# A change to a kernel

A Trainium2 kernel in Tile for eight cores. Each change is traced through the code before it is run; then its result is given, and at the end why.

## The inputs

From the reference program:

~~~python
D_MODEL = 1024
BATCH = 1
SEQ = 1024
DEPTH = 1
D_PLE = 256
RWKV_WIDTH = D_MODEL // 2
HEAD_SIZE = 64
N_HEADS = RWKV_WIDTH // HEAD_SIZE
POOL_WIDTH = D_MODEL - RWKV_WIDTH
POOL_WINDOWS = (2, 4, 8, 16)
N_POOL_GROUPS = len(POOL_WINDOWS)
POOL_GROUP = POOL_WIDTH // N_POOL_GROUPS
DECAY_LORA = 64
AAA_LORA = 64
GATE_LORA = 128
RWKV_SPLITS = (RWKV_WIDTH, 2 * RWKV_WIDTH, 3 * RWKV_WIDTH, 3 * RWKV_WIDTH + DECAY_LORA, 3 * RWKV_WIDTH + DECAY_LORA + AAA_LORA)
RWKV_IN = 3 * RWKV_WIDTH + DECAY_LORA + AAA_LORA + GATE_LORA
IN_WIDTH = RWKV_IN + POOL_WIDTH
D_FF = -(-8 * D_MODEL // (3 * 256)) * 256
ALPHA = (2.0 * DEPTH) ** 0.25
BETA = (8.0 * DEPTH) ** -0.25
LN_EPS = 1e-5
GN_EPS = 1e-5 * HEAD_SIZE
kernel_name = 'hybrid_rwkv7_pool_deepnorm'
~~~

The reference program's inputs, by name, type and shape, before any split over the cores:

~~~text
x: bfloat16 [1, 1024, 1024]
p: bfloat16 [1, 1, 1024, 256]
ln_in_g: bfloat16 [1024]
ln_in_b: bfloat16 [1024]
w_in: bfloat16 [1, 1024, 2304]
mu_shift: bfloat16 [1, 1792]
w0: bfloat16 [1, 512]
wl_up: bfloat16 [1, 64, 512]
a0: bfloat16 [1, 512]
al_up: bfloat16 [1, 64, 512]
gl_up: bfloat16 [1, 128, 512]
k_k: bfloat16 [1, 512]
k_a: bfloat16 [1, 512]
r_k: bfloat16 [1, 8, 64]
lnx_g: bfloat16 [1, 512]
lnx_b: bfloat16 [1, 512]
pool_w: bfloat16 [1, 4, 128, 128]
pool_scale: bfloat16 [1, 512]
w_out: bfloat16 [1, 1024, 1024]
ln1_g: bfloat16 [1, 1024]
ln1_b: bfloat16 [1, 1024]
ffn_gate: bfloat16 [1, 1024, 2816]
ffn_up: bfloat16 [1, 1024, 2816]
ffn_down: bfloat16 [1, 2816, 1024]
pl_proj: bfloat16 [1, 256, 1024]
pl_gate: bfloat16 [1, 1024, 1024]
ln2_g: bfloat16 [1, 1024]
ln2_b: bfloat16 [1, 1024]
~~~

## The kernel

This version passes the check below. Parts that the changes do not touch are left out, as marked.

~~~python
import ml_dtypes
import numpy as np
import concourse.bass as bass
from concourse import mybir
from concourse.kernels.custom_comms.mesh import tile_mesh_alltoall_device
from concourse.libnrt import PhysicalAddress, get_dma_mask_from_physical, logical_to_physical_core_id
from contextlib import ExitStack
AF = mybir.ActivationFunctionType
OP = mybir.AluOpType
BF = mybir.dt.bfloat16
F32 = mybir.dt.float32
ALL = ("core_a", "core_b", "hbm")
GROUPS = [list(range(8))]
CDEC = float(np.exp(-0.5))
ALPHA = float(2.0 ** 0.25)
LN_EPS = 1e-5
GN_EPS = 1e-5 * 64
NFF = 22
LEVELS = (2, 4, 8, 16, 32)
WIDE = ("ident", "rst", "up_s", "up_i", "cen", "ones")
HALF = ("id64", "us64", "u1", "l2", "l4", "l8", "l16", "l32")
KO = (0, 4, 1, 5, 2, 6, 3, 7)
# ... lines 23 to 43 left out
    def upper(b):
        return ((s // (2 * b)) == (t // (2 * b))) & ((t // b) % 2 == 1) & ((s // b) % 2 == 0)
# ... lines 46 to 71 left out
def kernel(tc, ins, outs):
    nc = tc.nc
    out = outs[0]
    V, A, G, PE, SP = nc.vector, nc.scalar, nc.gpsimd, nc.tensor, nc.sync
# ... lines 76 to 79 left out
    NT = tab.shape[1]
# ... lines 81 to 84 left out
    def cm(h, j):
        return (j // 2) * 4 + h * 2 + (j % 2)
    with ExitStack() as top:
# ... lines 88 to 92 left out
        masks = cp.tile([128, NT], BF, name="masks")
        wz = cp.tile([128, 512], BF, name="wz")
        V.memset(wz[:], 0.5)
        def warm(n, t):
            for _ in range(n):
                PE.matmul(t, lhsT=wz[:, 0:128], rhs=wz[:], start=True, stop=True)
        def mk(n):
            if n in WIDE:
                o = WIDE.index(n) * 128
                return masks[:, o:o + 128]
            o = len(WIDE) * 128 + HALF.index(n) * 64
            return masks[:, o:o + 64]
        ident = mk("ident")
        A.preload_act_table_set("natural_log_exp_and_others")
        xo = f1.tile([128, 1024], BF, name="xo")
        SP.dma_start(out=xo[:, 0:512], in_=ins["x"][0, :, 0:512])
        A.dma_start(out=xo[:, 512:1024], in_=ins["x"][0, :, 512:1024])
        vrA = f1.tile([18, 128], BF, name="vrA")
        A.dma_start(out=vrA[0:8, :], in_=ins["ln_in_g"].rearrange("(k p) -> k p", p=128))
        A.dma_start(out=vrA[8:16, :], in_=ins["ln_in_b"].rearrange("(k p) -> k p", p=128))
        G.dma_start(out=masks[:, 0:256], in_=tab_d[:, 0:256])
        G.dma_start(out=masks[:, 256:NT], in_=tab_d[:, 256:NT])
        wsl = f1.tile([128, 8, 448], BF, name="wsl")
# ... lines 116 to 120 left out
        mub = f1.tile([128, 2, 64], BF, name="mub")
        for i_, o_ in ((0, 512), (1, 0)):
            SP.dma_start(out=mub[:, i_, :], in_=ins["mu_shift"][0:1, bass.ds(pid * 64 + o_, 64)].to_broadcast([128, 64]))
        wsh = f1.tile([128, 2, 8, 64], BF, name="wsh")
        vrB = f1.tile([10, 128], BF, name="vrB")
        vrC = fa.tile([20, 128], BF, name="vrC")
        def dup(r, n):
            return vrB[r:r + n, :].rearrange("j (h c) -> j h c", h=2)
        A.dma_start(out=vrA[16:18, :], in_=ins["mu_shift"][0, 1536:1792].rearrange("(j c) -> j c", j=2))
        wal = cp.tile([128, 64], BF, name="wal")
        G.dma_start(out=wal[0:64, :], in_=ins["wl_up"][0])
        G.dma_start(out=wal[64:128, :], in_=ins["al_up"][0])
        for r, nm in ((2, "w0"), (3, "a0"), (4, "k_k")):
            G.dma_start(out=dup(r, 1), in_=ins[nm][0:1, :].unsqueeze(1).to_broadcast([1, 2, 64]))
        G.dma_start(out=dup(5, 1), in_=ins["k_a"][0:1, :].unsqueeze(1).to_broadcast([1, 2, 64]))
        G.dma_start(out=dup(6, 1), in_=ins["r_k"][0, 0:1, :].unsqueeze(1).to_broadcast([1, 2, 64]))
# ... lines 137 to 142 left out
        glt = cp.tile([128, 64], BF, name="glt")
        lgx = cp.tile([128, 64], BF, name="lgx")
        lbx = cp.tile([128, 64], BF, name="lbx")
        bandt = cp.tile([128, 4, 128], BF, name="bandt")
        edget = cp.tile([128, 2, 4, 16], BF, name="edget")
        vecA = cp.tile([128, 18], F32, name="vecA")
        derl = cp.tile([128, 2], F32, name="derl")
        vec = cp.tile([128, 30], F32, name="vec")
        der = cp.tile([128, 16], F32, name="der")
        ybT = cp.tile([128, 4, 128], BF, name="ybT")
        ycat = cp.tile([128, 8, 64], BF, name="ycat")
        ysend = cp.tile([128, 8, 64], BF, name="ysend")
        pin = cp.tile([128, 256], BF, name="pin")
        plp = cp.tile([128, 2, 1024], BF, name="plp")
        hTo = cp.tile([128, 8, 130], BF, name="hTo")
        G.memset(hTo[:, :, 0:2], 0.0)
        hTa = cp.tile([128, 8, 128], BF, name="hTa")
        zs = cp.tile([128, 3, 2, 256], BF, name="zs")
        lgg = cp.tile([128, 8, 64], BF, name="lgg")
        bvg = cp.tile([128, 8, 64], BF, name="bvg")
        epsg = cp.tile([128, 1], F32, name="epsg")
        V.memset(epsg[:], GN_EPS)
        epsl = cp.tile([128, 1], F32, name="epsl")
        V.memset(epsl[:], LN_EPS)
        ln15 = cp.tile([128, 1], F32, name="ln15")
        V.memset(ln15[:], 15.0 * float(np.log(2.0)))
        rst = fa.tile([128, 4, 128], BF, name="rst")
        G.tensor_copy(out=rst[:], in_=mk("rst").unsqueeze(1).to_broadcast([128, 4, 128]))
        def ln_stats(halves, pool, tagp):
            st = pool.tile([128, 2, 6], F32, name=tagp + "st")
            mv = pool.tile([128, 2], F32, name=tagp + "mv")
            rs = pool.tile([128, 1], F32, name=tagp + "rs")
            nb = pool.tile([128, 1], F32, name=tagp + "nb")
            for q in range(2):
                V.bn_stats(out=st[:, q, :], in_=halves[q])
            V.bn_aggr(out=mv[:], in_=st[:])
            A.activation(rs[:], mv[:, 1:2], AF.Ln, bias=epsl[:])
            A.activation(rs[:], rs[:], AF.Exp, scale=-0.5)
            V.scalar_tensor_tensor(out=nb[:], in0=mv[:, 0:1], scalar=-1.0, in1=rs[:], op0=OP.mult, op1=OP.mult)
            return rs, nb
        def transpose_affine(src, dst, vv, gi, bi, ks, split, o=0):
            tps = [[bank([128, 2, 128], BF, "tps") for _ in range(2)] for _ in range(2)]
            at = {}
# ... lines 186 to 197 left out
        hTe = [f1.tile([128, 8, 4, 130], BF, name="hTe%d" % i) for i in range(2)]
        lsend = f1.tile([128, 2, 130], BF, name="lsend")
        lg = fa.tile([128, 8, 2, 130], BF, name="lg")
        pm = top.enter_context(tc.psum_pool(name="pm", bufs=1))
        def bank(shape, dt=F32, nm="b"):
            return pm.tile(shape, dt, name=nm, tag="ps", bufs=6)
        def bank2(shape, dt=F32, nm="c"):
            return pm.tile(shape, dt, name=nm, tag="psq", bufs=2)
        UN = {"k": (256, 8), "r": (320, 7), "v": (384, 9)}
        zp = {n: bank([128, 2, 256], F32, "z" + n) for n in UN}
        ACTE, PEE, DVEE = mybir.EngineType.Activation, mybir.EngineType.PE, mybir.EngineType.DVE
        zwarm = zp["v"][:].rearrange("p a b -> p (a b)")
        with tc.manual_schedule(engines={ACTE, PEE, DVEE}):
# ... lines 211 to 216 left out
            xh = f1.tile([128, 1024], BF, name="xh")
# ... lines 218 to 224 left out
            t1l = f1.tile([128, 2, 128], F32, name="t1l")
# ... lines 226 to 237 left out
        PLE = mybir.EngineType.Pool
# ... lines 239 to 248 left out
        wout = wp.tile([128, 8, 1024], BF, name="wout", offset=0)
        gate = [wp.tile([128, 8, 1408], BF, name="gate%d" % i, offset=16384 + i * 22528) for i in range(2)]
        up = [wp.tile([128, 8, 1408], BF, name="up0", offset=16384 + 45056)]
        wu = wp.tile([128, 8, 512], BF, name="wu", offset=16384 + 67584)
        seed = hTe[1][0:1, 0, 0, 2:3]
        G.tensor_copy(out=wu[0:1, 0, 0:1], in_=seed)
        hTl = cp.tile([128, 8, 32], BF, name="hTl")
        G.tensor_copy(out=wout[0:1, 0, 0:1], in_=seed)
        G.tensor_copy(out=gate[0][0:1, 0, :].rearrange("p (q c) -> p q c", q=2)[:, :, 0], in_=hTe[1][0:1, 0, 0, 2:4])
        G.tensor_copy(out=up[0][0:1, 0, :].rearrange("p (q c) -> p q c", q=2)[:, :, 0], in_=hTe[1][0:1, 0, 0, 2:4])
        poolw = cp.tile([128, 4, 128], BF, name="poolw")
        G.tensor_copy(out=poolw[0:1, 0, 0:1], in_=seed)
        G.tensor_copy(out=glt[0:1, 0:1], in_=seed)
        G.tensor_copy(out=lgx[0:1, 0:1], in_=seed)
        G.tensor_copy(out=lbx[0:1, 0:1], in_=seed)
        G.tensor_copy(out=bandt[0:1, 0, 0:1], in_=seed)
        G.tensor_copy(out=edget[0:1, 0, 0, 0:1], in_=seed)
        G.tensor_copy(out=pin[0:1, 0:1], in_=seed)
        G.tensor_copy(out=plp[0:1, 0, 0:1], in_=seed)
        SP.dma_start(out=wu[:], in_=winv[:, :, 1792:2304])
        def halo(piece):
            V.tensor_copy(out=hTe[piece][:, 1:8, :, 1], in_=hTe[piece][:, 0:7, :, 129])
        def zmm(n, piece):
            col = UN[n][0]
            taps = 1 if n == "v" else 2
            for tap in range(taps):
                for k in range(4):
                    kk_ = piece * 4 + k
                    lt = wsl[:, kk_, col:col + 64] if tap == 0 else wsh[:, 0 if n == "k" else 1, kk_, :]
                    for q in range(2):
                        for h in range(2):
                            c0 = q * 4 + h * 2
                            PE.matmul(zp[n][64 * h:64 * h + 64, q, :], lhsT=lt, rhs=hTe[piece][:, c0:c0 + 2, k, 2 - tap:130 - tap], start=(piece == 0 and tap == 0 and k == 0 and q == 0), stop=(piece == 1 and tap == taps - 1 and k == 3 and q == 1))
        E32 = ("thw", "cs", "nrm", "csm")
        def ta(shape, dt, nm):
            if nm in ("sq", "rn", "rk"):
                return fa.tile(shape, dt, name=nm, tag="e16", bufs=2)
            if nm in E32:
                return fa.tile(shape, dt, name=nm, tag="e32", bufs=4)
            return fa.tile(shape, dt, name=nm)
        twd = ta([64, 8, 128], BF, "twd")
        psw = bank([128, 2, 256], F32, "psw")
        psa = bank([128, 2, 256], F32, "psa")
        thw = ta([128, 512], F32, "thw")
        tha = ta([128, 512], BF, "tha")
# ... lines 294 to 308 left out
        ane = ta([128, 512], BF, "ane")
        aq = ta([128, 4, 2, 128], BF, "aq")
        bn = ta([128, 4, 128], BF, "bn")
        k2 = ta([128, 512], BF, "k2")
# ... lines 313 to 316 left out
        def c4(t):
            return t[:].rearrange("p (a b) -> p a b", a=4)
        t1s = {}
        t2s = {}
        def shift_b(n):
            vi = UN[n][1]
            ps = zp[n]
            t1s[n] = t1 = fa.tile([128, 2, 256], F32, name="t1", tag="t1", bufs=1)
            t2s[n] = t_ = fa.tile([128, 2, 256], BF, name="t2", tag="t2", bufs=1)
            G.memset(t_[0:64, 0, 0:1], 0.0)
            A.activation(t1[:], ps[:], AF.Identity, scale=der[:, vi:vi + 1])
            A.activation(t_[:, :, 1:256], ps[:, :, 0:255], AF.Identity, scale=vec[:, vi:vi + 1])
            A.activation(t_[64:128, :, 0], ps[0:64, :, 255], AF.Identity, scale=vec[0:64, vi:vi + 1])
            A.activation(t_[0:64, 1, 0:1], ps[64:128, 0, 255:256], AF.Identity, scale=vec[64:128, vi:vi + 1])
        R2 = (slice(0, 64), slice(64, 128))
        def half(n, k):
            return mk(n).unsqueeze(1).to_broadcast([128, k, 64])
        LTd = ta([128, 8, 64], BF, "LTd")
        LTo = ta([64, 8, 64], BF, "LTo")
        U = fa.tile([128, 8, 64], BF, name="U", tag="U", bufs=2)
        M = fa.tile([128, 8, 64], BF, name="M", tag="M", bufs=2)
        bks = {}
        def bscores(jp):
            bks[jp] = bk = [bank([128, 2, 128]) for _ in range(2)]
            for m in range(2):
                for h in range(2):
                    j = jp * 2 + m
                    hs = R2[h]
                    PE.matmul(bk[h][0:64, m, 0:128], lhsT=bn[hs, j, 0:64], rhs=aq[hs, j, 0, :], start=True, stop=True)
                    PE.matmul(bk[h][64:128, m, 0:64], lhsT=bn[hs, j, 64:128], rhs=aq[hs, j, 0, 64:128], start=True, stop=True)
        def bevac(jp):
            gs = slice(jp * 4, jp * 4 + 4)
            for h in range(2):
                c0 = cm(h, jp * 2)
                V.tensor_tensor(out=LTd[:, c0:c0 + 2, :], in0=bks[jp][h][:, :, 0:64], in1=half("us64", 2), op=OP.mult)
            V.tensor_tensor(out=LTd[:, gs, :], in0=LTd[:, gs, :], in1=half("id64", 4), op=OP.add)
            V.tensor_tensor(out=U[:, gs, :], in0=LTd[:, gs, :], in1=half("u1", 4), op=OP.mult)
            ps = bank2([128, 4, 64])
            for i in range(4):
                for r in R2:
                    PE.matmul(ps[r, i, :], lhsT=U[r, jp * 4 + i, :], rhs=mk("id64")[r, :], start=True, stop=True)
            A.copy(M[:, gs, :], ps[:])
        uT = cp.tile([128, 2, 512], BF, name="uT")
        ups = {}
        def umm(ks):
            if 0 in ks:
                ups[0] = bank2([128, 512], F32, "ups")
            for k in ks:
                PE.matmul(ups[0][:], lhsT=hTo[:, k, 2:130], rhs=wu[:, k, :], start=(k == 0), stop=(k == 7))
        def uhalo():
            ups[1] = bank([128, 512], F32, "uph")
            for a in range(2):
                for j in range(4):
                    PE.matmul(ups[1][32 * j:32 * j + 32, :], lhsT=hTl[:, 2 * j + a, :], rhs=wu[:, 2 * j + a, :], start=(a == 0), stop=(a == 1), tile_position=(0, 32 * j))
        with tc.manual_schedule(engines={ACTE, PEE, DVEE}):
            def vrows(r_, n_, o_):
                vps = bank2([128, 32], BF, "vps2")
                PE.transpose(vps[:, 0:n_], r_[:], ident[0:n_, 0:n_])
                V.tensor_copy(out=vec[:, o_:o_ + n_], in_=vps[:, 0:n_])
            halo(0)
            zmm("k", 0)
            vrows(vrB, 10, 0)
            zmm("r", 0)
            V.tensor_scalar(out=der[:, 0:10], in0=vec[:, 0:10], scalar1=-1.0, scalar2=1.0, op0=OP.mult, op1=OP.add)
            V.tensor_scalar(out=der[:, 2:4], in0=vec[:, 2:4], scalar1=0.5, scalar2=None, op0=OP.mult)
            V.tensor_scalar(out=der[:, 4:5], in0=vec[:, 5:6], scalar1=0.5, scalar2=None, op0=OP.mult)
            V.tensor_scalar(out=der[:, 5:6], in0=vec[:, 5:6], scalar1=-0.5, scalar2=1.0, op0=OP.mult, op1=OP.add)
            V.tensor_tensor(out=lg[:, 1:8, :, 0], in0=lg[:, 1:8, :, 0], in1=lg[:, 0:7, :, 129], op=OP.add)
            A.activation(twd[:], lg[0:64, :, 0, 0:128], AF.Tanh)
            A.activation(sgd[:], lg[:, :, 1, 0:128], AF.Tanh, scale=0.5)
            for q in range(2):
                for h in range(2):
                    c0 = q * 4 + h * 2
                    PE.matmul(psa[64 * h:64 * h + 64, q, :], lhsT=wal[64:128, :], rhs=lg[64:128, c0:c0 + 2, 0, 0:128], start=True, stop=True)
            for q in range(2):
                for h in range(2):
# ... lines 393 to 417 left out
            QS = (slice(0, 256), slice(256, 512))
# ... lines 419 to 452 left out
        G.tensor_tensor(out=aq[:, :, 1, :], in0=rz.rearrange("p (a b) -> p a b", a=4), in1=eqx[:, :, 1:129], op=OP.mult)
        G.tensor_tensor(out=kt[:], in0=c4(k2), in1=ek[:], op=OP.mult)
        def shift_g(n):
            u = list(UN).index(n)
            G.tensor_tensor(out=zs[:, u], in0=t1s[n][:], in1=t2s[n][:], op=OP.add)
        bc = {}
        def bc_load(nm, pool, **kw):
            t = pool.tile([128, 1024], BF, name="bc_" + nm, **kw)
            SP.dma_start(out=t[:], in_=ins[nm][0].unsqueeze(0).to_broadcast([128, 1024]))
            bc[nm] = t
        gv = ins["ffn_gate"][0].rearrange("(k p) c -> p k c", p=128)
        uv = ins["ffn_up"][0].rearrange("(k p) c -> p k c", p=128)
        def w_load(wt, src, q):
            SP.dma_start(out=wt[q // 2][:, :, (q % 2) * 704:(q % 2) * 704 + 704], in_=src[:, :, q * 704:q * 704 + 704])
# ... lines 467 to 481 left out
        def t2(shape, dt, nm):
            return f2.tile(shape, dt, name=nm)
# ... lines 484 to 488 left out
        vcen = t2([128, 8, 64], BF, "vcen")
        ktok = t2([128, 8, 64], BF, "ktok")
        btok = t2([128, 8, 64], BF, "btok")
        ga = t2([128, 8, 2, 64], BF, "ga")
# ... lines 493 to 496 left out
        bh = ta([128, 4, 128], BF, "bh")
# ... lines 498 to 501 left out
        dF = fa.tile([64, 8, 64], F32, name="dF", tag="e32", bufs=4)
        G.tensor_tensor(out=dF[:], in0=ident[0:64, 0:64].unsqueeze(1).to_broadcast([64, 8, 64]), in1=f64[:].unsqueeze(2).to_broadcast([64, 8, 64]), op=OP.mult)
        def level(M, U, b, f1_, f2_, f3_, fpe):
            last = b == 32
            X = fa.tile([128, 8, 64], BF, name="X", tag="X", bufs=2)
            M2 = fa.tile([128, 8, 64], BF, name="M2", tag="M", bufs=2)
            U2 = U6 if last else fa.tile([128, 8, 64], BF, name="U2", tag="U", bufs=2)
            for g in range(2):
                gs = slice(g * 4, g * 4 + 4)
                ps = bank([128, 4, 64])
                for i in range(4):
                    for r in R2:
                        PE.matmul(ps[r, i, :], lhsT=LTd[r, g * 4 + i, :], rhs=M[r, g * 4 + i, :], start=True, stop=True)
                V.tensor_tensor(out=X[:, gs, :], in0=ps[:], in1=half("l%d" % b, 4), op=OP.mult)
            fpe()
            f1_()
            for g in range(2):
                gs = slice(g * 4, g * 4 + 4)
                ps = bank([128, 4, 64])
                for i in range(4):
                    for r in R2[:1] if last else R2:
                        PE.matmul(ps[r, i, :], lhsT=U[r, g * 4 + i, :], rhs=X[r, g * 4 + i, :], start=True, stop=True)
                if last:
                    A.copy(M2[0:64, gs, :], ps[0:64])
                else:
                    A.copy(M2[:, gs, :], ps[:])
                ps = bank([128, 4, 64])
                for i in range(4):
                    for r in R2:
                        PE.matmul(ps[r, i, :], lhsT=X[r, g * 4 + i, :], rhs=U[r, g * 4 + i, :], start=True, stop=True)
                cpy = (lambda o, i: V.tensor_copy(out=o, in_=i)) if g == 0 else A.copy
                if last:
                    for r in R2:
                        cpy(U2[r, gs, r], ps[r])
                else:
                    cpy(U2[:, gs, :], ps[:])
                if g == 0:
                    f2_()
            f3_()
            return M2, U2
        def none():
            pass
        kb = {}
        def kscores(jp, h):
            kb[jp, h] = bk = bank2([128, 2, 256])
            for m in range(2):
                j = jp * 2 + m
                PE.matmul(bk[:, m, :], lhsT=kt[R2[h], j, :], rhs=aq[R2[h], j, :, :].rearrange("p a b -> p (a b)"), start=True, stop=True)
        def amask(jp, h):
            c0 = cm(h, jp * 2)
            V.tensor_tensor(out=AkT[:, c0:c0 + 2, :], in0=kb[jp, h][:, :, 0:128], in1=up_s.to_broadcast([128, 2, 128]), op=OP.mult)
        def qmask(jp, h):
            c0 = cm(h, jp * 2)
            A.copy(QkT[:, c0:c0 + 2, :], kb[jp, h][:, :, 128:256])
            G.tensor_tensor(out=QkT[:, c0:c0 + 2, :], in0=QkT[:, c0:c0 + 2, :], in1=up_i.to_broadcast([128, 2, 128]), op=OP.mult)
        qb = {}
        def qscores(jp, h):
            qb[jp, h] = bk = bank2([128, 2, 128])
            for m in range(2):
                j = jp * 2 + m
                PE.matmul(bk[:, m, :], lhsT=bn[R2[h], j, :], rhs=aq[R2[h], j, 1, :], start=True, stop=True)
        def bmask(jp, h):
            c0 = cm(h, jp * 2)
            V.tensor_tensor(out=QbT[:, c0:c0 + 2, :], in0=qb[jp, h][:], in1=up_i.to_broadcast([128, 2, 128]), op=OP.mult)
        def totok(src, dst, cen=False):
            ps = bank([128, 4, 128], F32 if cen else BF, "tk")
            for j in range(4):
                if cen:
                    PE.matmul(ps[:, j, :], lhsT=src[:, j, :], rhs=mk("cen"), start=True, stop=True)
                else:
                    PE.transpose(ps[:, j, :], src[:, j, :], ident)
            for q in range(2):
                A.copy(dst[:, q * 4:q * 4 + 4, :].rearrange("p (h m) c -> p m h c", h=2), ps[:, 2 * q:2 * q + 2, :].rearrange("p m (h c) -> p m h c", h=2))
        vz4 = vz.rearrange("p (a b) -> p a b", a=4)
        def gatep():
            psg = bank([128, 8, 64])
            for c in range(8):
                PE.matmul(psg[:, c, :], lhsT=sgd[:, c, :], rhs=glt[:], start=True, stop=True)
            A.copy(gtok[:], psg[:])
        def bonus():
            for h in range(2):
                psb = bank([128, 8])
                for j in range(4):
                    c = cm(h, j)
                    PE.matmul(psb[:, c:c + 1], lhsT=rk[R2[h], j * 128:(j + 1) * 128], rhs=ones[R2[h], :], start=True, stop=True)
                A.copy(bon[:].rearrange("p (q h m) -> p q h m", q=2, h=2)[:, :, h], psb[:].rearrange("p (q h m) -> p q h m", q=2, h=2)[:, :, h])
        order.enter_context(tc.manual_schedule(engines={ACTE, PEE, DVEE}))
        if True:
            def vshift():
                shift_b("v")
                shift_g("v")
            M, U = level(M, U, 2, none, none, vshift, lambda: (totok(aq[:, :, 0, :], ga[:, :, 1, :])))
            G.tensor_copy(out=bandt[:, :, 0:16], in_=edget[:, 0])
            for j in range(4):
                G.tensor_scalar(out=bh[:, j, :], in0=bn[:, j, :], scalar1=ff[:, j:j + 1], scalar2=None, op0=OP.mult)
            for j in range(4):
                G.tensor_scalar(out=kh[:, j, :], in0=kt[:, j, :], scalar1=ff[:, j:j + 1], scalar2=None, op0=OP.mult)
            G.tensor_scalar(out=rk[:], in0=rz, scalar1=vec[:, 6:7], scalar2=None, op0=OP.mult)
            G.tensor_tensor(out=rk[:], in0=rk[:], in1=k2[:], op=OP.mult)
            M, U = level(M, U, 4, none, lambda: amask(0, 0), lambda: qmask(0, 0), lambda: (kscores(0, 0)))
            M, U = level(M, U, 8, none, lambda: (amask(0, 1), bmask(0, 0)), lambda: (qmask(0, 1), gatep()), lambda: (kscores(0, 1), qscores(0, 0)))
            M, U = level(M, U, 16, none, lambda: (amask(1, 0), bmask(0, 1)), lambda: (qmask(1, 0), totok(vz4, vcen[:], True), totok(bh[:], btok[:])), lambda: (kscores(1, 0), qscores(0, 1)))
            M, U = level(M, U, 32, none, lambda: (amask(1, 1), bmask(1, 0)), lambda: (qmask(1, 1), totok(kh[:], ktok[:])), lambda: (kscores(1, 1), qscores(1, 0)))
            X = fa.tile([128, 8, 64], BF, name="X6", tag="X", bufs=2)
            ps = bank([128, 8, 64])
            for c in range(8):
                PE.matmul(ps[64:128, c, :], lhsT=LTo[:, c, :], rhs=M[0:64, c, :], start=True, stop=True)
            psA = bank([128, 8, 64])
            for c in range(8):
                PE.matmul(psA[:, c, :], lhsT=AkT[:, c, :], rhs=vcen[:, c, :], start=True, stop=True)
            V.tensor_copy(out=X[64:128, 0:4, :], in_=ps[64:128, 0:4, :])
            A.copy(X[64:128, 4:8, :], ps[64:128, 4:8, :])
            ps = bank([128, 8, 64])
            for c in range(8):
                PE.matmul(ps[0:64, c, :], lhsT=X[64:128, c, :], rhs=U[64:128, c, 64:128], start=True, stop=True)
            V.tensor_copy(out=ga[:, 0:4, 0, :], in_=psA[:, 0:4, :])
            A.copy(ga[:, 4:8, 0, :], psA[:, 4:8, :])
            V.tensor_copy(out=U[0:64, 0:4, 64:128], in_=ps[0:64, 0:4, :])
            A.copy(U[0:64, 4:8, 64:128], ps[0:64, 4:8, :])
            qscores(1, 1)
            bonus()
            uhalo()
            ua = t2([128, 8, 2, 64], BF, "ua")
            for g in range(2):
                ps = bank([128, 4, 128])
                for i in range(4):
                    c = g * 4 + i
                    PE.matmul(ps[:, i, :], lhsT=U[:, c, :], rhs=ga[:, c].rearrange("p a b -> p (a b)"), start=True, stop=True)
                (V.tensor_copy if g == 0 else A.copy)(ua[:, g * 4:g * 4 + 4].rearrange("p c a b -> p c (a b)"), ps[:])
            totok(vz4, vtok[:])
            PT = t2([64, 8, 64], BF, "PT")
            for g in range(2):
                gs = slice(g * 4, g * 4 + 4)
                psp = bank([64, 4, 64])
                for c in range(g * 4, g * 4 + 4):
                    PE.matmul(psp[:, c - g * 4, :], lhsT=ua[:, c, 1, :], rhs=btok[:, c, :], start=True, stop=True)
                V.tensor_tensor(out=PT[:, gs], in0=psp[:], in1=dF[:, gs], op=OP.add)
            psQ = bank([64, 8, 64])
            for c in range(7):
                PE.matmul(psQ[:, c, :], lhsT=ktok[:, c, :], rhs=vcen[:, c, :], start=(c == 0), stop=False)
                PE.matmul(psQ[:, c, :], lhsT=btok[:, c, :], rhs=ua[:, c, 0, :], start=False, stop=(c == 6))
            A.copy(uT[:, 1, :], ups[1][:])
            qst = t2([64, 8, 64], F32, "qst")
            G.tensor_tensor(out=lgg[:], in0=gtok[:], in1=lgx[:].unsqueeze(1).to_broadcast([128, 8, 64]), op=OP.mult)
            QhT = t2([64, 8, 128], BF, "QhT")
            dT = t2([128, 4, 128], BF, "dT")
            def qhat(cs_):
                ps = bank([64, 4, 128], F32, "qh")
                for i, c in enumerate(cs_):
                    h, j = (c % 4) // 2, (c // 4) * 2 + c % 2
                    PE.matmul(ps[:, i, :], lhsT=ua[:, c, 1, :], rhs=QbT[:, c, :], start=True, stop=False)
                    PE.matmul(ps[:, i, :], lhsT=ident[:, R2[h]], rhs=aq[:, j, 1, :], start=False, stop=True)
                A.copy(QhT[:, cs_.start:cs_.stop, :], ps[:, 0:len(cs_), :])
            ssq = t2([128, 8], F32, "ssq")
            ysq = fa.tile([128, 8, 64], F32, name="ysq", tag="e32", bufs=4)
            yc = fa.tile([128, 8, 64], BF, name="yc", tag="e16", bufs=2)
            G.tensor_tensor(out=bvg[:], in0=vtok[:], in1=bon[:].unsqueeze(2).to_broadcast([128, 8, 64]), op=OP.mult)
            G.tensor_tensor(out=bvg[:], in0=bvg[:], in1=lbx[:].unsqueeze(1).to_broadcast([128, 8, 64]), op=OP.add)
            G.tensor_tensor(out=bvg[:], in0=bvg[:], in1=gtok[:], op=OP.mult)
            def gn(lo, hi, pso):
                n = hi - lo
                c_ = slice(lo, hi)
                def a1():
                    if n == 1:
                        A.activation(ysq[:, lo, :], pso[:, 0, :], AF.Square, accum_out=ssq[:, lo:hi])
                    else:
                        A.activation(ysq[:, c_], pso[:], AF.Square)
                        V.tensor_reduce(out=ssq[:, c_], in_=ysq[:, c_], axis=mybir.AxisListType.X, op=OP.add)
                    A.activation(ssq[:, c_], ssq[:, c_], AF.Ln, bias=epsg[:], scale=1.0 / 64)
                    A.activation(ssq[:, c_], ssq[:, c_], AF.Exp, scale=-0.5)
                def a2():
                    if n == 1:
                        V.scalar_tensor_tensor(out=yc[:, lo, :], in0=pso[:, 0, :], scalar=ssq[:, lo:hi], in1=lgg[:, lo, :], op0=OP.mult, op1=OP.mult)
                    else:
                        V.tensor_tensor(out=yc[:, c_], in0=pso[:], in1=ssq[:, c_].unsqueeze(2).to_broadcast([128, n, 64]), op=OP.mult)
                def a3():
                    if n > 1:
                        V.tensor_tensor(out=yc[:, c_], in0=yc[:, c_], in1=lgg[:, c_], op=OP.mult)
                    V.tensor_tensor(out=ysend[:, c_], in0=yc[:, c_], in1=bvg[:, c_], op=OP.add)
                return [a1, a2, a3]
            todo = []
            psos = {}
            Ss = {}
            def state(c):
                Ss[c] = Sn = f2.tile([64, 64], BF, name="S", tag="S", bufs=4)
                if c == 0:
                    V.tensor_copy(out=Sn[:], in_=psQ[:, 0, :])
                    return
                psq = bank2([64, 64], F32, "psq")
                PE.matmul(psq[:], lhsT=PT[:, c, :], rhs=Ss[c - 1][:], start=True, stop=True)
                V.tensor_tensor(out=Sn[:], in0=psq[:], in1=qst[:, c, :], op=OP.add)
            def opart(c):
                for lo, hi in ((0, 4), (4, 7), (7, 8)):
                    if c == lo:
                        pso = bank([128, hi - lo, 64], F32, "pso")
                        for c_ in range(lo, hi):
                            psos[c_] = (pso, lo, hi)
                pso, lo, hi = psos[c]
                PE.matmul(pso[:, c - lo, :], lhsT=QkT[:, c, :], rhs=vcen[:, c, :], start=True, stop=False)
                PE.matmul(pso[:, c - lo, :], lhsT=QbT[:, c, :], rhs=ua[:, c, 0, :], start=False, stop=(c == 0))
            def spart(c):
                pso, lo, hi = psos[c]
                PE.matmul(pso[:, c - lo, :], lhsT=QhT[:, c, :], rhs=Ss[c - 1][:], start=False, stop=True)
                if c == hi - 1:
                    todo.append(gn(lo, hi, pso))
            def pool_band():
                psd = bank([128, 4, 128], F32, "psd")
                for g in range(4):
                    PE.matmul(psd[:, g, :], lhsT=uT[:, 0, g * 128:g * 128 + 128], rhs=bandt[:, g, :], start=(g == 0), stop=False)
                for g in range(4):
                    PE.matmul(psd[:, g, 0:16], lhsT=uT[:, 1, g * 128:g * 128 + 128], rhs=edget[:, 1, g, :], start=False, stop=(g == 3))
                A.copy(dT[:], psd[:])
            A.copy(qst[:, 1:7], psQ[:, 1:7, :])
            state(0)
            state(1)
            bmask(1, 1)
            qhat(range(1, 4))
            state(2)
            opart(0)
            opart(1)
            spart(1)
            qhat(range(4, 6))
            state(3)
            pool_band()
            opart(2)
            spart(2)
            state(4)
            opart(3)
            spart(3)
            qhat(range(6, 8))
            state(5)
            vrows(vrC, 20, 10)
            opart(4)
            spart(4)
            opart(5)
            state(6)
            spart(5)
            opart(6)
            spart(6)
            opart(7)
            spart(7)
            psy = bank([128, 4, 128], F32, "psy")
            for g in range(4):
                PE.matmul(psy[:, g, :], lhsT=poolw[:, g, :], rhs=dT[:, g, :], start=True, stop=True)
            for fs in todo:
                for f in fs:
                    f()
            for g in range(4):
                A.activation(ybT[:, g, :], psy[:, g, :], AF.Identity, scale=vec[:, 10 + g:11 + g])
            pps = bank2([128, 2, 128], BF, "ppT")
            for k in range(2):
                PE.transpose(pps[:, k, :], pin[:, k * 128:(k + 1) * 128], ident)
            pT = cp.tile([128, 2, 128], BF, name="pT")
            A.copy(pT[:], pps[:])
            mix = [bank([128, 512], F32, "mixp") for _ in range(2)]
            for k in range(8):
                PE.matmul(mix[k // 4][:, (k % 4) * 128:(k % 4) * 128 + 128], lhsT=hTa[:, k, :], rhs=ident, start=(k % 4 == 0), stop=False)
            for n in range(2):
                for k in range(4):
                    PE.matmul(mix[n][:], lhsT=ybT[:, k, :], rhs=wout[:, 4 + k, n * 512:n * 512 + 512], start=False, stop=False)
        tile_mesh_alltoall_device(tc, ycat[:], ysend[:], replica_groups=GROUPS)
        fbs.close()
        fas.close()
        up.append(wp.tile([128, 8, 1408], BF, name="up1", offset=16384 + 67584))
        G.tensor_copy(out=gate[1][0:1, 0, :].rearrange("p (q c) -> p q c", q=2)[:, :, 0], in_=ycat[0:1, 0, 0:2])
        G.tensor_copy(out=up[1][0:1, 0, :].rearrange("p (q c) -> p q c", q=2)[:, :, 0], in_=ycat[0:1, 0, 0:2])
        with tc.sbuf_pool(name="back", bufs=1, reuse_waits="tile") as bp:
            pp = bp.tile([128, 1024], BF, name="pp")
# ... lines 770 to 775 left out
            down = bp.tile([128, NFF, 1024], BF, name="down")
            if True:
                yps = [bank([128, 2, 128], BF, "yps") for _ in range(2)]
                yaT = bp.tile([128, 4, 128], BF, name="yaT")
                for k in range(4):
                    PE.transpose(yps[k // 2][:, k % 2, :], ycat[:, 2 * k:2 * k + 2, :].rearrange("p a b -> p (a b)"), ident)
                V.tensor_copy(out=yaT[:, 0:2], in_=yps[0][:])
                A.copy(yaT[:, 2:4], yps[1][:])
                l1cuts = ((0, 512), (512, 768), (768, 1024))
                for lo, hi in l1cuts:
                    for k in range(4):
                        PE.matmul(mix[lo // 512][:, lo % 512:lo % 512 + hi - lo], lhsT=yaT[:, k, :], rhs=wout[:, k, lo:hi], start=False, stop=(k == 3 and hi % 512 == 0))
                plg = wp.tile([128, 8, 1024], BF, name="plg", offset=0)
                SP.dma_start(out=plg[:], in_=ins["pl_gate"][0].rearrange("(k p) c -> p k c", p=128))
# ... lines 790 to 796 left out
                x1 = bp.tile([128, 1024], BF, name="x1", tag="x1", bufs=1)
                st1 = bp.tile([128, 3, 6], F32, name="st1")
                mv1 = bp.tile([128, 2], F32, name="mv1")
                rs1 = bp.tile([128, 1], F32, name="rs1")
                nb1 = bp.tile([128, 1], F32, name="nb1")
                for n, (lo, hi) in enumerate(l1cuts):
                    V.bn_stats(out=st1[:, n, :], in_=mix[lo // 512][:, lo % 512:lo % 512 + hi - lo])
                V.bn_aggr(out=mv1[:], in_=st1[:])
                A.activation(rs1[:], mv1[:, 1:2], AF.Ln, bias=epsl[:])
                A.activation(rs1[:], rs1[:], AF.Exp, scale=-0.5)
                V.scalar_tensor_tensor(out=nb1[:], in0=mv1[:, 0:1], scalar=-1.0, in1=rs1[:], op0=OP.mult, op1=OP.mult)
                for lo, hi in ((0, 128), (128, 256), (256, 512)):
                    V.tensor_scalar(out=x1[:, lo:hi], in0=mix[0][:, lo:hi], scalar1=mv1[:, 0:1], scalar2=rs1[:], op0=OP.subtract, op1=OP.mult)
                    A.activation(x1[:, 512 + lo:512 + hi], mix[1][:, lo:hi], AF.Identity, bias=nb1[:], scale=rs1[:])
                h1T = bp.tile([128, 8, 128], BF, name="h1T")
                pqs = []
                for n in range(2):
                    pq = bank2([128, 512], F32, "ppp")
                    pqs.append(pq)
                    for k in range(2):
                        PE.matmul(pq[:], lhsT=pT[:, k, :], rhs=plp[:, k, n * 512:n * 512 + 512], start=(k == 0), stop=(k == 1))
                transpose_affine(x1, h1T, vec, 14, 22, KO, (0, 1, 2, 3))
                for n in range(2):
                    A.copy(pp[:, n * 512:n * 512 + 512], pqs[n][:])
                hb = bp.tile([128, 1024], BF, name="hb")
                G.tensor_tensor(out=hb[:], in0=x1[:], in1=bc["ln1_g"][:], op=OP.mult)
                G.tensor_tensor(out=hb[:], in0=hb[:], in1=bc["ln1_b"][:], op=OP.add)
                fT = bp.tile([128, NFF, 128], BF, name="fT")
                for b in range(6):
# ... lines 826 to 833 left out
                    sl = bp.tile([128, 4, 128], BF, name="sl", tag="sl", bufs=2)
                    A.activation(sl[:, 0:nb_, :], pg[:], AF.Silu)
                    V.tensor_tensor(out=fT[:, 4 * b:4 * b + nb_, :], in0=sl[:, 0:nb_, :], in1=pu[:], op=OP.mult)
                ee = bp.tile([128, 1024], F32, name="ee", tag="ee", bufs=1)
# ... lines 838 to 850 left out
                h2 = bp.tile([128, 1024], F32, name="h2")
                st = bp.tile([128, 3, 6], F32, name="l2st")
                mv = bp.tile([128, 2], F32, name="l2mv")
                rs = bp.tile([128, 1], F32, name="l2rs")
                nb = bp.tile([128, 1], F32, name="l2nb")
# ... lines 856 to 864 left out
                ob = [wp.tile([128, hi - lo], BF, name="ob%d" % lo, offset=16384 + 16384 + 4096 + 2 * lo) for lo, hi in outs_]
                every = [wp.tile([128, 8, hi - lo], BF, name="every%d" % lo, offset=16384 + 16 * lo) for lo, hi in outs_]
                xh2 = bp.tile([128, 512], BF, name="xh2", tag="x1", bufs=1)
# ... lines 868 to 891 left out
                        def put(n, side):
                            lo, hi = outs_[n]
                            if side < 0:
                                A.dma_start(out=out[0, 0:128, lo:hi], in_=ob[n][:])
                                return
                            rs_ = sides[side]
                            here = every[n][:, rs_.start:rs_.stop, :]
                            cc.wait_inc(cc.sems[2 * n + side], incs[side], acquire=[here])
                            SP.dma_start(out=out[0, rs_.start * 128:rs_.stop * 128, lo:hi].rearrange("(r p) f -> p r f", p=128), in_=here)
# ... lines 901 to 903 left out
~~~

## The check

Each version is built for the chip and then run in the instruction-level simulator with its race detector on. The run must end, and the outputs must be finite and agree with the reference within bounds. A version can fail by a data race, a semaphore race, a deadlock, NaN or inf, wrong values, a read of memory that it has not written, or a refusal by the build. The simulator fills memory that was never written with NaN and refuses most reads of bytes that still belong to an earlier tile. Tile gives a tile its slot at its first write; tiles of one tag take their slots in the order in which the code first writes them, while other ready work may be reordered; a deadlock over slots is found when the kernel is built. The race detector takes semaphore waits and drains, with what follows from them, as order. Queue order serves between TensorE's matmuls and transposes, except in the row-tile case below; on another engine it does not order a compute instruction's write after an earlier compute instruction's read, whatever the distance. It also counts as data races, when nothing orders them, two engines on one PSUM bank and 32-partition quadrant, reads included; two matmuls from different row tiles of one tiling mode into one bank and quadrant; and two Pool instructions in which different Q7 cores both read or both write the same 16 partitions, the cores being counted from each operand's start partition. A wait on an engine's compute instruction covers its earlier compute instructions. Most reads of SBUF or PSUM bytes last written under another tensor's name are refused, padding included.

## Change 1, to the kernel above

~~~diff
--- before.py
+++ after.py
@@ -318,13 +318,16 @@
             return t[:].rearrange("p (a b) -> p a b", a=4)
         t1s = {}
         t2s = {}
-        def shift_b(n):
+        def shift_a(n):
             vi = UN[n][1]
             ps = zp[n]
             t1s[n] = t1 = fa.tile([128, 2, 256], F32, name="t1", tag="t1", bufs=1)
             t2s[n] = t_ = fa.tile([128, 2, 256], BF, name="t2", tag="t2", bufs=1)
             G.memset(t_[0:64, 0, 0:1], 0.0)
             A.activation(t1[:], ps[:], AF.Identity, scale=der[:, vi:vi + 1])
+        def shift_b(n):
+            vi = UN[n][1]
+            ps, t_ = zp[n], t2s[n]
             A.activation(t_[:, :, 1:256], ps[:, :, 0:255], AF.Identity, scale=vec[:, vi:vi + 1])
             A.activation(t_[64:128, :, 0], ps[0:64, :, 255], AF.Identity, scale=vec[0:64, vi:vi + 1])
             A.activation(t_[0:64, 1, 0:1], ps[64:128, 0, 255:256], AF.Identity, scale=vec[64:128, vi:vi + 1])
@@ -590,7 +593,7 @@
             def vshift():
                 shift_b("v")
                 shift_g("v")
-            M, U = level(M, U, 2, none, none, vshift, lambda: (totok(aq[:, :, 0, :], ga[:, :, 1, :])))
+            M, U = level(M, U, 2, none, none, lambda: (uhalo(), shift_a("v")), lambda: (totok(aq[:, :, 0, :], ga[:, :, 1, :])))
             G.tensor_copy(out=bandt[:, :, 0:16], in_=edget[:, 0])
             for j in range(4):
                 G.tensor_scalar(out=bh[:, j, :], in0=bn[:, j, :], scalar1=ff[:, j:j + 1], scalar2=None, op0=OP.mult)
@@ -598,10 +601,19 @@
                 G.tensor_scalar(out=kh[:, j, :], in0=kt[:, j, :], scalar1=ff[:, j:j + 1], scalar2=None, op0=OP.mult)
             G.tensor_scalar(out=rk[:], in0=rz, scalar1=vec[:, 6:7], scalar2=None, op0=OP.mult)
             G.tensor_tensor(out=rk[:], in0=rk[:], in1=k2[:], op=OP.mult)
-            M, U = level(M, U, 4, none, lambda: amask(0, 0), lambda: qmask(0, 0), lambda: (kscores(0, 0)))
-            M, U = level(M, U, 8, none, lambda: (amask(0, 1), bmask(0, 0)), lambda: (qmask(0, 1), gatep()), lambda: (kscores(0, 1), qscores(0, 0)))
-            M, U = level(M, U, 16, none, lambda: (amask(1, 0), bmask(0, 1)), lambda: (qmask(1, 0), totok(vz4, vcen[:], True), totok(bh[:], btok[:])), lambda: (kscores(1, 0), qscores(0, 1)))
+            M, U = level(M, U, 4, none, lambda: amask(0, 0), vshift, lambda: (kscores(0, 0)))
+            M, U = level(M, U, 8, none, lambda: (amask(0, 1), bmask(0, 0)), lambda: (qmask(0, 0), qmask(0, 1), gatep()), lambda: (kscores(0, 1), qscores(0, 0)))
+            M, U = level(M, U, 16, none, lambda: (amask(1, 0), bmask(0, 1)), lambda: (qmask(1, 0), totok(vz4, vcen[:], True), totok(bh[:], btok[:]), A.copy(uT[:, 1, :], ups[1][:])), lambda: (kscores(1, 0), qscores(0, 1)))
             M, U = level(M, U, 32, none, lambda: (amask(1, 1), bmask(1, 0)), lambda: (qmask(1, 1), totok(kh[:], ktok[:])), lambda: (kscores(1, 1), qscores(1, 0)))
+            dT = t2([128, 4, 128], BF, "dT")
+            def pool_band():
+                psd = bank([128, 4, 128], F32, "psd")
+                for g in range(4):
+                    PE.matmul(psd[:, g, :], lhsT=uT[:, 0, g * 128:g * 128 + 128], rhs=bandt[:, g, :], start=(g == 0), stop=False)
+                for g in range(4):
+                    PE.matmul(psd[:, g, 0:16], lhsT=uT[:, 1, g * 128:g * 128 + 128], rhs=edget[:, 1, g, :], start=False, stop=(g == 3))
+                return psd
+            vrows(vrC, 20, 10)
             X = fa.tile([128, 8, 64], BF, name="X6", tag="X", bufs=2)
             ps = bank([128, 8, 64])
             for c in range(8):
@@ -609,6 +621,7 @@
             psA = bank([128, 8, 64])
             for c in range(8):
                 PE.matmul(psA[:, c, :], lhsT=AkT[:, c, :], rhs=vcen[:, c, :], start=True, stop=True)
+            psd = pool_band()
             V.tensor_copy(out=X[64:128, 0:4, :], in_=ps[64:128, 0:4, :])
             A.copy(X[64:128, 4:8, :], ps[64:128, 4:8, :])
             ps = bank([128, 8, 64])
@@ -619,8 +632,9 @@
             V.tensor_copy(out=U[0:64, 0:4, 64:128], in_=ps[0:64, 0:4, :])
             A.copy(U[0:64, 4:8, 64:128], ps[0:64, 4:8, :])
             qscores(1, 1)
+            A.copy(dT[:], psd[:])
+            bmask(1, 1)
             bonus()
-            uhalo()
             ua = t2([128, 8, 2, 64], BF, "ua")
             for g in range(2):
                 ps = bank([128, 4, 128])
@@ -629,6 +643,9 @@
                     PE.matmul(ps[:, i, :], lhsT=U[:, c, :], rhs=ga[:, c].rearrange("p a b -> p (a b)"), start=True, stop=True)
                 (V.tensor_copy if g == 0 else A.copy)(ua[:, g * 4:g * 4 + 4].rearrange("p c a b -> p c (a b)"), ps[:])
             totok(vz4, vtok[:])
+            psy = bank([128, 4, 128], F32, "psy")
+            for g in range(4):
+                PE.matmul(psy[:, g, :], lhsT=poolw[:, g, :], rhs=dT[:, g, :], start=True, stop=True)
             PT = t2([64, 8, 64], BF, "PT")
             for g in range(2):
                 gs = slice(g * 4, g * 4 + 4)
@@ -639,14 +656,11 @@
             psQ = bank([64, 8, 64])
             for c in range(7):
                 PE.matmul(psQ[:, c, :], lhsT=ktok[:, c, :], rhs=vcen[:, c, :], start=(c == 0), stop=False)
-                PE.matmul(psQ[:, c, :], lhsT=btok[:, c, :], rhs=ua[:, c, 0, :], start=False, stop=(c == 6))
-            A.copy(uT[:, 1, :], ups[1][:])
-            qst = t2([64, 8, 64], F32, "qst")
+                PE.matmul(psQ[:, c, :], lhsT=btok[:, c, :], rhs=ua[:, c, 0, :], start=False, stop=False)
             G.tensor_tensor(out=lgg[:], in0=gtok[:], in1=lgx[:].unsqueeze(1).to_broadcast([128, 8, 64]), op=OP.mult)
             QhT = t2([64, 8, 128], BF, "QhT")
-            dT = t2([128, 4, 128], BF, "dT")
             def qhat(cs_):
-                ps = bank([64, 4, 128], F32, "qh")
+                ps = bank2([64, 4, 128], F32, "qh")
                 for i, c in enumerate(cs_):
                     h, j = (c % 4) // 2, (c // 4) * 2 + c % 2
                     PE.matmul(ps[:, i, :], lhsT=ua[:, c, 1, :], rhs=QbT[:, c, :], start=True, stop=False)
@@ -665,8 +679,8 @@
                     if n == 1:
                         A.activation(ysq[:, lo, :], pso[:, 0, :], AF.Square, accum_out=ssq[:, lo:hi])
                     else:
-                        A.activation(ysq[:, c_], pso[:], AF.Square)
-                        V.tensor_reduce(out=ssq[:, c_], in_=ysq[:, c_], axis=mybir.AxisListType.X, op=OP.add)
+                        for c in range(lo, hi):
+                            A.activation(ysq[:, c, :], pso[:, c - lo, :], AF.Square, accum_out=ssq[:, c:c + 1])
                     A.activation(ssq[:, c_], ssq[:, c_], AF.Ln, bias=epsg[:], scale=1.0 / 64)
                     A.activation(ssq[:, c_], ssq[:, c_], AF.Exp, scale=-0.5)
                 def a2():
@@ -684,12 +698,9 @@
             Ss = {}
             def state(c):
                 Ss[c] = Sn = f2.tile([64, 64], BF, name="S", tag="S", bufs=4)
-                if c == 0:
-                    V.tensor_copy(out=Sn[:], in_=psQ[:, 0, :])
-                    return
-                psq = bank2([64, 64], F32, "psq")
-                PE.matmul(psq[:], lhsT=PT[:, c, :], rhs=Ss[c - 1][:], start=True, stop=True)
-                V.tensor_tensor(out=Sn[:], in0=psq[:], in1=qst[:, c, :], op=OP.add)
+                if c:
+                    PE.matmul(psQ[:, c, :], lhsT=PT[:, c, :], rhs=Ss[c - 1][:], start=False, stop=True)
+                V.tensor_copy(out=Sn[:], in_=psQ[:, c, :])
             def opart(c):
                 for lo, hi in ((0, 4), (4, 7), (7, 8)):
                     if c == lo:
@@ -702,63 +713,67 @@
             def spart(c):
                 pso, lo, hi = psos[c]
                 PE.matmul(pso[:, c - lo, :], lhsT=QhT[:, c, :], rhs=Ss[c - 1][:], start=False, stop=True)
-                if c == hi - 1:
+                if c == hi - 1 and lo:
                     todo.append(gn(lo, hi, pso))
-            def pool_band():
-                psd = bank([128, 4, 128], F32, "psd")
-                for g in range(4):
-                    PE.matmul(psd[:, g, :], lhsT=uT[:, 0, g * 128:g * 128 + 128], rhs=bandt[:, g, :], start=(g == 0), stop=False)
-                for g in range(4):
-                    PE.matmul(psd[:, g, 0:16], lhsT=uT[:, 1, g * 128:g * 128 + 128], rhs=edget[:, 1, g, :], start=False, stop=(g == 3))
-                A.copy(dT[:], psd[:])
-            A.copy(qst[:, 1:7], psQ[:, 1:7, :])
+            def gn0():
+                pso = psos[0][0]
+                for c in range(4):
+                    A.activation(ysq[:, c, :], pso[:, c, :], AF.Square, accum_out=ssq[:, c:c + 1])
+                A.activation(ssq[:, 0:4], ssq[:, 0:4], AF.Ln, bias=epsg[:], scale=1.0 / 64)
+                A.activation(ssq[:, 0:4], ssq[:, 0:4], AF.Exp, scale=-0.5)
+                for c in range(4):
+                    A.activation(yc[:, c, :], pso[:, c, :], AF.Identity, scale=ssq[:, c:c + 1])
+                G.tensor_tensor(out=yc[:, 0:4], in0=yc[:, 0:4], in1=lgg[:, 0:4], op=OP.mult)
+                G.tensor_tensor(out=ysend[:, 0:4], in0=yc[:, 0:4], in1=bvg[:, 0:4], op=OP.add)
+            def ymix(n, ks):
+                for k in ks:
+                    PE.matmul(mix[n][:], lhsT=ybT[:, k, :], rhs=wout[:, 4 + k, n * 512:n * 512 + 512], start=False, stop=False)
+            def hmix(n):
+                mix.append(bank([128, 512], F32, "mixp"))
+                for k in range(4 * n, 4 * n + 4):
+                    PE.matmul(mix[n][:, (k % 4) * 128:(k % 4) * 128 + 128], lhsT=hTa[:, k, :], rhs=ident, start=(k % 4 == 0), stop=False)
+            mix = []
             state(0)
+            qhat(range(1, 4))
             state(1)
-            bmask(1, 1)
-            qhat(range(1, 4))
-            state(2)
             opart(0)
             opart(1)
+            for g in range(4):
+                A.activation(ybT[:, g, :], psy[:, g, :], AF.Identity, scale=vec[:, 10 + g:11 + g])
+            hmix(0)
+            state(2)
             spart(1)
+            opart(2)
+            spart(2)
             qhat(range(4, 6))
             state(3)
-            pool_band()
-            opart(2)
-            spart(2)
-            state(4)
             opart(3)
             spart(3)
+            gn0()
+            hmix(1)
+            state(4)
             qhat(range(6, 8))
-            state(5)
-            vrows(vrC, 20, 10)
             opart(4)
             spart(4)
             opart(5)
+            state(5)
+            spart(5)
+            ymix(0, (0,))
+            opart(6)
             state(6)
-            spart(5)
-            opart(6)
             spart(6)
             opart(7)
             spart(7)
-            psy = bank([128, 4, 128], F32, "psy")
-            for g in range(4):
-                PE.matmul(psy[:, g, :], lhsT=poolw[:, g, :], rhs=dT[:, g, :], start=True, stop=True)
-            for fs in todo:
-                for f in fs:
-                    f()
-            for g in range(4):
-                A.activation(ybT[:, g, :], psy[:, g, :], AF.Identity, scale=vec[:, 10 + g:11 + g])
             pps = bank2([128, 2, 128], BF, "ppT")
             for k in range(2):
                 PE.transpose(pps[:, k, :], pin[:, k * 128:(k + 1) * 128], ident)
             pT = cp.tile([128, 2, 128], BF, name="pT")
+            for fs in todo:
+                for f in fs:
+                    f()
+            ymix(0, (1, 2, 3))
+            ymix(1, range(4))
             A.copy(pT[:], pps[:])
-            mix = [bank([128, 512], F32, "mixp") for _ in range(2)]
-            for k in range(8):
-                PE.matmul(mix[k // 4][:, (k % 4) * 128:(k % 4) * 128 + 128], lhsT=hTa[:, k, :], rhs=ident, start=(k % 4 == 0), stop=False)
-            for n in range(2):
-                for k in range(4):
-                    PE.matmul(mix[n][:], lhsT=ybT[:, k, :], rhs=wout[:, 4 + k, n * 512:n * 512 + 512], start=False, stop=False)
         tile_mesh_alltoall_device(tc, ycat[:], ysend[:], replica_groups=GROUPS)
         fbs.close()
         fas.close()
~~~

### Trace

1. The hunks in order:
 - `shift_b` is split. `shift_a("v")` allocates t1/t2 (tags t1, t2, bufs=1), does the memset and the first activation from `zp["v"]`. `shift_b` keeps the three shifted activations.
 - Level 2's f3 becomes `uhalo(), shift_a("v")`, so `ups[1]` (tag ps) opens earlier.
 - Level 4's f3 becomes `vshift`. `qmask(0, 0)` moves to level 8's f3. `A.copy(uT[:, 1, :], ups[1][:])` moves to level 16's f3. These touch tags psq and ps.
 - `dT`, `pool_band` and `vrows(vrC, 20, 10)` move up. `psd` (ps) is opened after `psA`, and `dT` is evacuated after `qscores(1,1)`.
 - `bmask(1, 1)` moves ahead of `bonus`, and the old `uhalo()` call is removed.
 - `psy` (ps) moves to after `totok(vz4, vtok[:])`.
 - `psQ` stays open, `qst` goes, and `qhat` moves to tag psq.
 - `gn` uses `accum_out` per `c`. `state` accumulates into `psQ`.
 - `gn0`, `ymix` and `hmix` are new, and the tail is reordered.

2. Split shift. `t1s[n]` and `t2s[n]` are set in `shift_a` during level 2 and used by `shift_b`/`shift_g` in level 4. `zp["v"]` now holds its ps slot through level 4. Its bytes do not change after `zmm`. The activations write disjoint columns of t2: 1:256 on all rows, column 0 of partitions 64 to 127, `[0:64, 1, 0]`, and the memset's `[0:64, 0, 0]`. Every byte that `shift_g` reads is written, so the split is sound.

3. Tag ps in the levels. Does holding `zp["v"]` and `ups[1]` exhaust six banks? In level 4 those two leave four. One level opens two X banks, then two banks per g, each evacuated by a DVE or ACT instruction written directly after its matmuls, and `amask`/`kscores` use the other tag. Four banks suffice. `ups[1]` is released in level 16 by the moved copy, which reads it after `uhalo`. No problem here.

4. Tag psq in levels 4 and 8. The declaration is `pm.tile(shape, dt, name=nm, tag="psq", bufs=2)`. Both `kscores` (`kb[jp, h] = bk = bank2([128, 2, 256])`) and `qscores` (`qb[jp, h] = bk = bank2([128, 2, 128])`) draw from it. Each kb tile has two readers: `amask` reads columns 0:128 on DVE, and `qmask` reads columns 128:256 through `A.copy(QkT[:, c0:c0 + 2, :], kb[jp, h][:, :, 128:256])` on ACT. A slot is free only after both.
 - Passing code: level 4's fpe opens kb(0,0), f2 masks it and f3 copies it, so it is free. Level 8's fpe opens kb(0,1) and qb(0,0), which makes two tiles. f2 frees qb(0,0) and f3 frees kb(0,1). Level 16 opens two again. The peak is exactly two, the number of slots.
 - After the change: level 4's fpe opens kb(0,0) and f2 runs `amask(0, 0)`, but f3 is only `vshift`. kb(0,0) is therefore still live when level 8 begins. Level 8's fpe, `(kscores(0, 1), qscores(0, 0))`, opens kb(0,1) in the second slot and then asks for a third tile, qb(0,0).

5. Can either slot come free before qb(0,0) is first written? The last read of kb(0,0) is `qmask(0, 0)`, and that of kb(0,1) is `qmask(0, 1)`. Both are in level 8's `f3_()`. In `level`, the code order is: X matmuls and masks, `fpe()`, `f1_()`, then for each g the `U`-by-`X` matmuls, `A.copy(M2[:, gs, :], ps[:])`, the second matmuls and their copies, with `f2_()` after those of g == 0, and last `f3_()`.
 - The region is under `order.enter_context(tc.manual_schedule(engines={ACTE, PEE, DVEE}))`, which names PE, ACT and DVE, so each keeps the written order.
 - PE: the qb(0,0) matmul comes before the `U`-by-`X` matmuls of level 8.
 - ACT: `A.copy(M2...)` of level 8 comes before the copy in `qmask(0, 0)`, and it reads the bank that those later PE matmuls write.
 - The loop is: the qb(0,0) matmul waits for a psq slot; the slot waits for ACT's `qmask` copy; that copy stands behind `A.copy(M2)`; that copy waits for PE matmuls standing behind the qb(0,0) matmul. The cycle is closed.

6. Could something break the cycle? Older psq tiles such as `ups[0]` and level-independent ones can only use up slots, never add any. DVE's `bmask(0, 0)` in f2 needs qb(0,0) itself, so it waits as well. ACT has ready work in `qmask(0, 0)`, since kb(0,0) was written in level 4, but it stands later in ACT's fixed order. A scheduler free to hoist ACT work would escape, and the named engines rule that out. A slot cycle is found when the kernel is built.

7. Remaining psq use. In level 16, kb(1,0) and qb(0,1) would fit again after level 8's two copies. Level 32 has kb(1,1) and qb(1,0), both read before `vrows(vrC...)`. `bmask(1, 1)` now precedes `qhat`, so qb(1,1) is free by then. Only level 8 exceeds two.

8. Tag ps in the tail. Just after `pool_band`, ps, `psA` and `psd` are open, plus the next ps, which makes four. Later `psQ`, `psy`, pso(0-4) and mix[0] make four, with `psy` released by the `ybT` activations written before `hmix(0)`. After `gn0` reads pso(0-4), the open banks are `psQ`, mix[0], mix[1], pso(4-7) and pso(7-8), five in all. It fits.

9. `psQ` accumulation. Only c = 0's first matmul has `start=True`. The Trainium skill's PSUM page says that clears the written bits of the whole bank in the written quadrants, and that a later matmul without the flag overwrites where the bit is clear and adds where it is set. The columns for c are disjoint, so `state(c)` with `start=False` adds PT·S onto the right sum. That page also allows a synchronised read of a partial sum. DVE's read of `psQ[:, c, :]` produces `Ss[c]`, which the next PE write to that bank consumes, so the two accesses are ordered. c = 7 is never needed.

10. `gn0` on Pool works on SBUF only: `yc`, `lgg`, `bvg`, `ysend`. ACT reads pso with a per-partition scale, which is legal. `ybT` uses `vec` columns 10 to 13, written by `vrows(vrC...)` earlier. `pool_band` reads `uT[:, 1]` after its level 16 copy. The writers of `uT[:, 0]` and `hTl` are in lines left out and are not judged.

11. Weighing: the numerical rework holds where it is visible. Moving `qmask(0, 0)` one level later leaves three live tiles on a two-slot tag, with the releasing reads behind work that depends on the blocked matmul. That follows from the fixed order of PE and ACT and precedes any run. The forecast is a deadlock over psq slots, reported while building.

Verdict before the run: it deadlocks (chance of passing: 4 in 100).

### Result

The version deadlocked.

~~~text
concourse.bass_interp.DeadlockException: Deadlock detected!
Tile plg_1365 (needed by I-1366, InstDMACopy from kernel.py::804) is waiting for a slot of tag 'offset=0 bytes=16384 bufs=1 align_bytes=32' of pool 'wts' (bufs=1); all of that tag's slots are held by wout_289.
Tile bc_ln2_g_1832 (needed by I-1833, InstDMACopy from kernel.py::464) is waiting for a slot of tag 'offset=32768 bytes=2048 bufs=1 align_bytes=32' of pool 'wts' (bufs=1); live tiles on the bytes of that tag's free slots: gate0_290.
Tile bc_ln2_b_1834 (needed by I-1835, InstDMACopy from kernel.py::464) is waiting for a slot of tag 'offset=34816 bytes=2048 bufs=1 align_bytes=32' of pool 'wts' (bufs=1); live tiles on the bytes of that tag's free slots: gate0_290.
Tile c_857 (needed by I-858, InstMatmult from kernel.py::565) is waiting for a slot of tag 'psq' of pool 'pm' (bufs=2); all of that tag's slots are held by c_783, c_854.
If the tiles on a line above must be live at the same time, raise bufs= for their tag or give some of them another tag.
If tiles on the same bytes must be live at the same time, give one of them other bytes, for example with offset= or a larger ring window.
Core 0, ins I-859, InstMatmult from kernel.py::565 deadlocked waiting for instruction I-858, InstMatmult from kernel.py::565 to start in instruction I-859
Core 0, ins I-861, InstMatmult from kernel.py::526 deadlocked waiting for instruction I-859, InstMatmult from kernel.py::565 to start in instruction I-861
Core 0, ins I-862, InstMatmult from kernel.py::526 deadlocked waiting for instruction I-861, InstMatmult from kernel.py::526 to start in instruction I-862
Core 0, ins I-863, InstMatmult from kernel.py::526 deadlocked waiting for instruction I-861, InstMatmult from kernel.py::526 to start in instruction I-863
Core 0, ins I-865, InstMatmult from kernel.py::526 deadlocked waiting for instruction I-862, InstMatmult from kernels/tile_own_e
~~~

## Trying a fix

Steps 4 and 5 found this: c_857 is the qb(0,0) tile of I-858, held out of 'psq' (bufs=2) by c_783, kb(0,0), and c_854, kb(0,1). This repair reads kb(0,0) on ACT before level 8 copies; restoring its level 4 place leaves the scores' order alone.

~~~diff
--- before.py
+++ after.py
@@ -602,6 +602,6 @@
             G.tensor_scalar(out=rk[:], in0=rz, scalar1=vec[:, 6:7], scalar2=None, op0=OP.mult)
             G.tensor_tensor(out=rk[:], in0=rk[:], in1=k2[:], op=OP.mult)
-            M, U = level(M, U, 4, none, lambda: amask(0, 0), vshift, lambda: (kscores(0, 0)))
-            M, U = level(M, U, 8, none, lambda: (amask(0, 1), bmask(0, 0)), lambda: (qmask(0, 0), qmask(0, 1), gatep()), lambda: (kscores(0, 1), qscores(0, 0)))
+            M, U = level(M, U, 4, none, lambda: amask(0, 0), lambda: (vshift(), qmask(0, 0)), lambda: (kscores(0, 0)))
+            M, U = level(M, U, 8, none, lambda: (amask(0, 1), bmask(0, 0)), lambda: (qmask(0, 1), gatep()), lambda: (kscores(0, 1), qscores(0, 0)))
             M, U = level(M, U, 16, none, lambda: (amask(1, 0), bmask(0, 1)), lambda: (qmask(1, 0), totok(vz4, vcen[:], True), totok(bh[:], btok[:]), A.copy(uT[:, 1, :], ups[1][:])), lambda: (kscores(1, 0), qscores(0, 1)))
             M, U = level(M, U, 32, none, lambda: (amask(1, 1), bmask(1, 0)), lambda: (qmask(1, 1), totok(kh[:], ktok[:])), lambda: (kscores(1, 1), qscores(1, 0)))
~~~

Both readers of kb(0,0) now precede level 8 on ACT and DVE, so kb(0,1) and qb(0,0) make exactly two psq tiles; levels 16 and 32 also hold two. The split shift, early uhalo and pool band stay. Nothing new is opened on ps, where the tail peaks at five of six. The remaining risk is a fault that the deadlock hid in the psQ accumulation or the reordered tail, or a left-out writer of hTl. Chance of passing: 87 in 100.

The patched version stopped with an error in the simulator.

~~~text
concourse.bass_interp.WorkerFailure: Worker process crashed during simulation: 1 (exit code 1), 2 (exit code 1), 3 (exit code 1), 4 (exit code 1), 5 (exit code 1), 6 (exit code 1), 7 (exit code 1), 8 (exit code 1)
Worker 1 raised RuntimeError: Attempt to read from psum tensor b_1179 but that data is in the middle of an accumulation group.
(The other workers' errors are in this exception's `raised`, and on stderr.)
~~~

### A second try, on top of the first

The first fault is gone: the build passes, and a second fault that the deadlock hid now shows in the simulator. It refuses a read of b_1179 inside an accumulation group. psQ takes bank's default name b, and it is the only such tile whose stop the change removed: c = 0 opens with start=True, the other thirteen matmuls have stop=False, and state(0) then reads column 0. The old stop=(c == 6) closed the bank before the read. Restoring it would leave every later state adding after a stop, for which no printed line is a precedent. This repair closes a group before each read. state(c) can hold the whole sum of column c: ktok with start, btok, then PT with stop, as pso does.

~~~diff
--- before.py
+++ after.py
@@ -655,7 +655,4 @@
                 V.tensor_tensor(out=PT[:, gs], in0=psp[:], in1=dF[:, gs], op=OP.add)
             psQ = bank([64, 8, 64])
-            for c in range(7):
-                PE.matmul(psQ[:, c, :], lhsT=ktok[:, c, :], rhs=vcen[:, c, :], start=(c == 0), stop=False)
-                PE.matmul(psQ[:, c, :], lhsT=btok[:, c, :], rhs=ua[:, c, 0, :], start=False, stop=False)
             G.tensor_tensor(out=lgg[:], in0=gtok[:], in1=lgx[:].unsqueeze(1).to_broadcast([128, 8, 64]), op=OP.mult)
             QhT = t2([64, 8, 128], BF, "QhT")
@@ -699,4 +696,6 @@
             def state(c):
                 Ss[c] = Sn = f2.tile([64, 64], BF, name="S", tag="S", bufs=4)
+                PE.matmul(psQ[:, c, :], lhsT=ktok[:, c, :], rhs=vcen[:, c, :], start=True, stop=False)
+                PE.matmul(psQ[:, c, :], lhsT=btok[:, c, :], rhs=ua[:, c, 0, :], start=False, stop=(c == 0))
                 if c:
                     PE.matmul(psQ[:, c, :], lhsT=PT[:, c, :], rhs=Ss[c - 1][:], start=False, stop=True)
~~~

Each column is opened, summed and closed inside its own state(c), so no read falls in an open group. A later start clears only written bits, and by then the earlier columns are complete. Tile orders the next ktok matmul after DVE's read of the bank, with no loop, since that read needs only earlier matmuls. psQ still takes one ps slot. What remains is a fault further down the reordered tail or in a left-out line. Chance of passing: 88 in 100.

The patched version passed the check.

The run confirms the whole kernel in the simulator, not on a chip. The deadlock is cured. For the second fault, where only the checker objects, the patch cures it for the check. It gives up the `ktok` and `btok` sums issued ahead of the states: from `state(1)` on, each state's first matmul now waits for DVE's read of the bank in the state before it. Restoring `stop=(c == 6)` was not run.

## Why change 1 failed

The rule for the first fault comes from the code: a slot of `psq` is free only after both readers of its tile, and `tc.manual_schedule(engines={ACTE, PEE, DVEE})` keeps each engine's written order. Before the change, `qmask(0, 0)` in level 4's `f3` freed the slot in time. The lines on `plg` and `bc_ln2` name tiles of the back part, likely stalled behind this.

The second fault has its own rule, which comes from the simulator: PSUM data may not be read while it is in the middle of an accumulation group. Before the change, `stop=(c == 6)` closed the group ahead of both reads of `psQ`, the copy to `qst` and the copy in `state(0)`. The Trainium skill's PSUM page allows a synchronised read of a partial sum on the hardware, so this is a refusal by the check and not a wrong sum on the chip.

On a chip. The build stops while the instructions are being ordered, so no program exists and nothing reaches a chip.

The trace in hindsight. Steps 4 and 5 decided the deadlock, and they hold.

Recounted, the counts of step 8 stand: at most four banks just after `pool_band`, and five at the end, namely `psQ`, two mixes and two pso.

Step 9 is right about the written bits and the hardware's reads, but it did not weigh that the change leaves the group of `psQ` without a stop before the first read, and the simulator refused that read. Step 11's "the numerical rework holds where it is visible" was therefore too wide for the check. The patched version keeps the sum in `psQ` but opens and closes a group for each column, so its pass does not test adding to columns opened together, as step 9 describes. Step 10 left the writers of `uT[:, 0]` and `hTl` unjudged, and the passing run found no fault there.

To carry over. When a reader of a PSUM tile is moved later under a fixed engine order, count the live tiles of its tag at every allocation in between, and check whether the releasing read stands behind work that needs the next slot. When a change removes a `stop`, find the next read of that bank, because a check may refuse a read that the hardware allows.
